# A change to a kernel

A Trainium2 kernel in raw Bass. Each change is traced through the code before it is run; then its result is given, and at the end why.

## The inputs

From the reference program:

~~~python
D_MODEL = 1024
BATCH = 1
SEQ = 1024
DEPTH = 2
D_CONV = 512
CONV_WIDTH = 31
N_HEADS = 8
D_HEAD_OUT = 64
D_ATTN = N_HEADS * D_HEAD_OUT
D_MIX = D_CONV + D_ATTN
Q_LORA = 256
KV_LORA = 128
N_IDX_HEADS = 8
D_IDX = 64
TOPK_MAX = 256
N_BUCKETS = 32
MAX_DISTANCE = 128
Q_BLOCK = 128
EPS = 1e-6
SPLIT_SIZES = (D_CONV, D_CONV, D_CONV, Q_LORA, KV_LORA, D_IDX, N_IDX_HEADS, D_ATTN)
D_IN_PROJ = sum(SPLIT_SIZES)
DEPTH_2 = 1
D_RG = D_MODEL
RG_BLOCK_W = 256
RG_BLOCKS = D_RG // RG_BLOCK_W
CONV_W = 4
RG_C = 8.0
HG_EXPAND = 128
HG_HEADS = D_MODEL // HG_EXPAND
HG_DK = HG_EXPAND
HG_DV = D_MODEL // HG_HEADS
HG_CHUNK = 32
F_MIN = 1e-30
D_FF = 4 * D_MODEL
NORM_EPS = 1e-6
SPLIT_SIZES_2 = (D_RG, D_RG, HG_HEADS * HG_DK, HG_HEADS * HG_DK, HG_HEADS * HG_DV, HG_HEADS * HG_DV, D_MODEL, D_MODEL)
D_IN = sum(SPLIT_SIZES_2)
SPLIT_POINTS = tuple(np.cumsum(SPLIT_SIZES_2)[:-1].tolist())
_drawn_inputs = setup_inputs
def setup_inputs(seed=0):
    out = dict(first_inputs(seed))
    for name, value in second_inputs(seed + 1).items():
        if name != "x":
            out[name + "_2"] = value
    return out
def setup_inputs(seed=0):
    import zlib
    import numpy as np
    out = dict(_drawn_inputs(seed))
    spreads = {}
    factors = {'conv_b': 2.841,
     'conv_ln_b': 3.891,
     'q_norm_g': 3.692,
     'norm_mix_2': 3.859,
     'b_r_2': 55.567,
     'b_i_2': 28.669,
     'hg_norm_2': 23.253,
     'norm_mlp_2': 12.406,
     'norm_final_2': 7.409,
     'conv_b_2': 5.228}
    for name, (base, spread) in spreads.items():
        noise = np.random.default_rng([zlib.crc32(name.encode()), seed]).standard_normal(out[name].shape)
        drawn = base * np.exp(spread * noise) if base else spread * noise
        out[name] = __import__('jax').numpy.asarray(drawn.astype(out[name].dtype))
    for name, factor in factors.items():
        out[name] = (out[name] * factor).astype(out[name].dtype)
    return out
~~~

## The kernel

This version passes the check below. Parts that the changes do not touch are left out, as marked.

~~~python
from contextlib import ExitStack
import concourse.bass as bass
import concourse.mybir as mybir
import numpy as np
F32, BF16, I32 = mybir.dt.float32, mybir.dt.bfloat16, mybir.dt.int32
ALU, ACT, AX = mybir.AluOpType, mybir.ActivationFunctionType, mybir.AxisListType
P = 128
DC = 512
T = 1024
NT = T // P
D = 1024
KT = D // P
LAYERS = 2
NH = 8
# ... lines 15 to 21 left out
NEG = -3.0e38
# ... lines 23 to 36 left out
SEVEN = [n for n, (l, c) in enumerate(CHUNKS) if l == 2 and c[:-1] in B_CHUNKS and c[:-1] != "ri" and c not in ("xa0", "f0", "q0")]
# ... lines 38 to 52 left out
    big = 16 + (np.log(nf / np.float32(16)) / np.float32(np.log(8.0)) * np.float32(16)).astype(np.int32)
# ... lines 54 to 69 left out
def build(nc, ap, events):
    ctx = ExitStack()
    with ctx:
# ... lines 73 to 82 left out
        s_conv_act = ctx.enter_context(nc.semaphore("conv_act"))
# ... lines 84 to 99 left out
        s_ht_hi = ctx.enter_context(nc.semaphore("ht_hi"))
# ... lines 101 to 103 left out
        s_lmax = ctx.enter_context(nc.semaphore("lmax"))
        s_nf_in = ctx.enter_context(nc.semaphore("nf_in"))
        s_out = [ctx.enter_context(nc.semaphore(f"out{i}")) for i in range(2)]
        s_prob = ctx.enter_context(nc.semaphore("prob"))
        s_pt_hi = ctx.enter_context(nc.semaphore("pt_hi"))
        s_pt_lo = ctx.enter_context(nc.semaphore("pt_lo"))
        s_qt_hi = ctx.enter_context(nc.semaphore("qt_hi"))
# ... lines 111 to 134 left out
        s_turn = ctx.enter_context(nc.semaphore("turn"))
# ... lines 136 to 140 left out
        s_weigh = ctx.enter_context(nc.semaphore("weigh"))
# ... lines 142 to 157 left out
        readers = (s_act_setup, s_c_out, s_p_out, s_conv_act, s_conv_dve, s_dve_setup, s_dve_step, s_found, s_gemm, s_hf, s_hf_act, s_hgrn_act, s_hgrn_dve, s_ht_lo, s_latent_act, s_latent_dve, s_lmax, s_v_lo, s_pt_lo, s_qt_lo, s_read_act, s_relu, s_ya_lo, s_turn, s_weigh, s_x_sum, s_x_y, s_ya)
# ... lines 159 to 161 left out
        def mark(sem, *what, by=1):
            counts[sem.name] = counts.get(sem.name, 0) + by
            assert (sem.name, *what) not in seen, (sem.name, what)
            seen[(sem.name, *what)] = counts[sem.name]
            return by
        def also(sem, *what):
            seen[(sem.name, *what)] = counts[sem.name]
        def when(sem, *what):
            return events[(sem.name, *what)] if events else 1
        con = sb("con", [P, NCON])
        ident, ones, reverse = con[:, 0:128], con[:, 128:256], con[:, 256:384]
        reverse_b = sb("reverse_b", [P, P], BF16)
        relb = sb("relb", [32, NH])
# ... lines 175 to 188 left out
        toep_hi = arena[:, tail + 256:tail + 1280].bitcast(BF16).rearrange("p (h j) -> p h j", h=NH)
        toep_lo = arena[:, tail + 1280:tail + 2304].bitcast(BF16).rearrange("p (h j) -> p h j", h=NH)
        gate_row = arena[:, tail + 2304:tail + 4352].rearrange("p (l d) -> p l d", l=2)
        def fl(at, n):
            assert at + n <= AR, (at, n, AR)
            return arena[:, at:at + n]
# ... lines 195 to 198 left out
        big = [psum("big0", [P, 1024]), psum("big1", [P, 1024])]
# ... lines 200 to 206 left out
        pools = {"big": two[0:2], "q": [(big[i // 2][:, i % 2 * 512:i % 2 * 512 + 512], (i,)) for i in (2, 3, 0, 1)], "t": one[0:2], "o": one[2:4], "c": one[0:3], "pt": one[0:3], "ov": one[3:4], "f": one[3:4], "c2": two[2:4], "mlp": two, "u": one[0:1], "p2": one[1:2], "p5": one[2:3]}
# ... lines 208 to 222 left out
        def tile(pool, *what):
            return pools[pool][slot[what]][0]
# ... lines 225 to 229 left out
        def span(n):
            if n in SEVEN_AT:
                return SEVEN_AT[n] % 2 * 7 * PART, 7 * PART
            if CHUNKS[n] == (2, "q0"):
# ... lines 234 to 267 left out
        at = 4096 + NG * XW
# ... lines 269 to 272 left out
        at += 5120
        QI = [bf(at + 512 * h, 1024) for h in range(NH)]
        ADA = fl(at, 4096).rearrange("p (r k n) -> p r k n", r=4, k=2)
        YC = fl(at, 4096).rearrange("p (i c) -> p i c", i=PH)
        LN_T = [bf(at, 4096).rearrange("p (c t) -> p c t", c=4), bf(at + 2048, 4096).rearrange("p (c t) -> p c t", c=4)]
        QT = [[bf(at + 1024 * i, 1024).rearrange("p (h t) -> p h t", h=NH), bf(at + 1024 * i + 512, 1024).rearrange("p (h t) -> p h t", h=NH)] for i in range(2)]
        PT = [[bf(at + 2048 + 1024 * i, 1024), bf(at + 2048 + 1024 * i + 512, 1024)] for i in range(2)]
        at += 4096
        SC = fl(at, 4224)
        TOEP = fl(at, 2048).rearrange("p (h j) -> p h j", h=NH)
# ... lines 283 to 289 stand in the diff
        at += 2048
        GR = [fl(at, 512), fl(at + 512, 512)]
        RBC = fl(at, 1024)
        at += 1024
        HF = [fl(at, 512), fl(at + 512, 512)]
        at += 1024
        at += 256
        B1_END = at
        assert B1_END <= tail
        TBS = range(2, NT)
        ON_ACT = (NT - 4, NT - 3)
        sc_at = [0, 0]
        for tb in range(2, NT):
# ... lines 303 to 305 left out
        for tb in range(3, NT):
# ... lines 307 to 314 left out
        cb = [PB[1].rearrange("p (k m) -> p k m", k=KT), HFW.rearrange("p (k m) -> p k m", k=KT)]
# ... lines 316 to 321 left out
        def mask_of(tb):
            return causal[:, P:2 * P] if tb == 0 else causal[:, :] if tb == 1 else score[tb]
        def s_(at, n=1):
            return small[:, at:at + n]
        S_SSQ, S_RSTD, S_SSQ2, S_RSTD2, S_GS, S_W, S_NMX = 0, 8, 16, 24, 32, 96, 160
        S_CNT, S_KEEP, S_T, S_C, S_EPS = 168, 176, 184, 240, 248
        S_SUM8, S_RIN8 = 200, 216
        GSL = [s_(S_GS + 16 * i, 16) for i in range(4)]
# ... lines 330 to 393 left out
        def _(sp):
# ... lines 395 to 429 left out
            sp.dma_start(TOEP, bass.AP(AP_["rb"].tensor, 0, [[1, P], [384, NH], [1, 2 * P]])).then_inc(s_toep_in, mark(s_toep_in, by=16))
# ... lines 431 to 433 left out
            for n in range(RAW_RING, len(CHUNKS)):
                weights(n)
                if n == CHUNK_AT[(0, "wg1")]:
                    sp.wait_ge(s_ht_lo, when(s_ht_lo, "all", 0))
# ... lines 438 to 446 left out
                if n == CHUNK_AT[(1, "wg1")]:
                    sp.wait_ge(s_ht_lo, when(s_ht_lo, "all", 1))
                    sp.dma_start(CBROW, AP_["conv_b"][1:2, :].partition_broadcast(P)).then_inc(s_cb_in, mark(s_cb_in, 1, by=16))
                for l in range(LAYERS):
                    if n == (l + 1) * len(L_CHUNKS) + 1:
                        sp.wait_ge(s_weigh, when(s_weigh, "ov", l, NT - 1, NH - 1))
                        sp.wait_ge(s_turn, when(s_turn, "all", l, NT - 1, NH - 1))
# ... lines 454 to 474 left out
        def _(pool):
            pool.memset(causal[:, :], 0.0).then_inc(s_causal_zero, mark(s_causal_zero))
            pool.wait_ge(s_causal_zero, when(s_causal_zero))
            pool.affine_select(causal[:, P:2 * P], causal[:, P:2 * P], pattern=[[-1, P]], compare_op=ALU.is_ge, fill=-NEG, base=0, channel_multiplier=1).then_inc(s_causal_set, mark(s_causal_set))
            for n in range(len(CHUNKS)):
# ... lines 480 to 482 left out
                if n in SEVEN_AT:
                    if n == SEVEN[0]:
                        pool.wait_ge(s_ht_lo, when(s_ht_lo, "all", 2))
# ... lines 486 to 513 left out
                if CHUNKS[n][1].startswith("up") and int(CHUNKS[n][1][2:]) in STRASSEN:
# ... lines 515 to 517 left out
                    if j == STRASSEN[0]:
                        pool.wait_ge(s_ht_lo, when(s_ht_lo, "all", 3))
# ... lines 520 to 548 left out
        def _(pe):
            def gemm_f(l, name, ct, key, rhs=hT, kts=KT, cols=None, pool="big", cw=256, N=T, between=None):
# ... lines 551 to 554 left out
                for half in range(N // 512):
# ... lines 556 to 585 left out
            def transpose_x(l):
                for half in range(2):
                    for j in range(4):
                        pe.wait_ge(s_xn, when(s_xn, l, half * 4 + j))
                    for kp in range(4):
                        g = take(pe, "big", "hx", l, half, kp)
                        for kk in range(2):
                            for j in range(4):
                                k = 2 * kp + kk
                                ins = pe.transpose(g[:, kk * 512 + j * P:kk * 512 + (j + 1) * P],
                                                   X_TOK[:, half * 4 + j, k * P:(k + 1) * P], ident)
                        ins.then_inc(s_gemm, mark(s_gemm, "hx", l, half, kp))
                        ada_pieces(l, 1)
            def turn_x(l, half, kps):
# ... lines 600 to 602 left out
                for kp in kps:
                    g = take(pe, "c2", "hx", l, half, kp)
                    for kk in range(2):
                        for j in range(4):
                            k = 2 * kp + kk
                            ins = pe.transpose(g[:, kk * 512 + j * P:kk * 512 + (j + 1) * P],
                                               x_tok(l)[:, half * 4 + j, k * P:(k + 1) * P], ident)
# ... lines 610 to 656 left out
            def gates_by_token(l, c, turn=None):
                pe.wait_ge(s_w_split, when(s_w_split, CHUNK_AT[(l, f"g{c + 2}")]))
                w = chunk(l, f"g{c + 2}", KT)
                for tp in range(4):
                    for q in range(3 if turn and tp == 3 else 0):
                        turn(q)
                    g = take(pe, "big", "gt", l, c, tp)
                    for j in range(2):
                        t0 = (2 * tp + j) * P
                        for k in range(KT):
                            ins = mm3(pe, g[:, j * 512:j * 512 + 256], [x[:, k, t0:t0 + P] for x in hT],
                                      [x[:, k, :] for x in w], k == 0, k == KT - 1)
                            if turn and tp == 3 and (KT * j + k) % 3 == 2:
                                turn(3 + (KT * j + k) // 3)
# ... lines 671 to 686 left out
            def conv_turn(l, half):
                for jh in range(2):
                    pe.wait_ge(s_conv_dve, when(s_conv_dve, "glu", l, half, jh))
                for q in range(4 * half, 4 * half + 4):
                    g = take(pe, "c", "xt", l, q)
                    for i in range(4):
                        ins = pe.transpose(g[:, i * P:(i + 1) * P], GLU[:, 4 * q + i, :, :].rearrange("p j c -> p (j c)"), ident)
# ... lines 694 to 705 left out
            def normed_turn(l, q):
# ... lines 707 to 710 left out
                for i in range(4):
                    ins = pe.transpose(g[:, i * P:(i + 1) * P], YC[:, 4 * ih + i, ct * P:(ct + 1) * P], ident)
# ... lines 713 to 721 left out
            for i in range(16):
# ... lines 723 to 726 left out
                if i == 7:
                    pe.wait_ge(s_hot_in, when(s_hot_in))
                    pe.wait_ge(s_relb_in, when(s_relb_in))
                    pe.matmul(take(pe, "t", "bias")[0:NH, 0:384], relb[:, :], hot[:, :], start=True, stop=True).then_inc(s_turn, mark(s_turn, "bias"))
            pe.wait_ge(s_con_in, when(s_con_in))
            for l in range(LAYERS):
                if l:
                    first_gemm(l, "cq", [("cq", l, 0), ("cq", l, 1)])
                else:
                    transpose_x(l)
                    pe.wait_ge(s_ht_lo, when(s_ht_lo, "all", l))
# ... lines 738 to 756 left out
                ins.then_inc(s_turn, mark(s_turn, "wi", l))
# ... lines 758 to 769 left out
                for tb in range(2, NT):
                    N = (tb + 1) * P
                    for h in range(NH):
                        g = take(pe, "big", "s", l, tb, h)
                        for c0 in range(0, N, 512):
                            c1 = min(N, c0 + 512)
# ... lines 776 to 819 left out
                steps = [(tb, h) for tb in range(NT) for h in range(NH)]
                def queries(tb):
                    g = take(pe, "big", "qt", l, tb)
                    for h in range(NH):
# ... lines 824 to 827 left out
                def logits(tb, h):
                    N = (tb + 1) * P
                    pe.wait_ge(s_qt_lo, when(s_qt_lo, l, tb))
                    g = take(pe, "big", "lg", l, tb, h)
                    near = max(0, N - 2 * P)
                    q = [x[:, h, :] for x in QT[tb % 2]]
                    cuts = sorted({0, near, N} | {512} if N > 512 else {0, near, N})
                    for c0, c1 in zip(cuts, cuts[1:]):
                        mm3(pe, g[:, c0:c1], q, [x[:, c0:c1] for x in KVT], True, c0 < near)
                        if c0 >= near:
                            b0 = c0 - (N - 2 * P)
                            pe.matmul(g[:, c0:c1], reverse_b[:, :], toep_hi[:, h, b0:b0 + c1 - c0], start=False, stop=False)
                            ins = pe.matmul(g[:, c0:c1], reverse_b[:, :], toep_lo[:, h, b0:b0 + c1 - c0], start=False, stop=True)
                    ins.then_inc(s_gemm, mark(s_gemm, "lg", l, tb, h))
                def turn(tb, h):
                    pe.wait_ge(s_prob, when(s_prob, l, tb, h))
# ... lines 844 to 850 stand in the diff
                    g = take(pe, "big", "v", l, s)[:, 0:512]
                    mm3(pe, g, [x[:, s * P:(s + 1) * P] for x in KVT], [x[:, 0, 0:512] for x in uv], True, True).then_inc(s_turn, mark(s_turn, "v", l, s))
                def weigh(tb, h):
                    if h == 0:
                        pe.wait_ge(s_v_lo, when(s_v_lo, l, tb))
                        take(pe, "ov", "o", l, tb)
                    pe.wait_ge(s_pt_lo, when(s_pt_lo, l, tb, h))
                    g = tile("ov", "o", l, tb)[:, h * 64:(h + 1) * 64]
                    for s in range(tb + 1):
                        ins = mm3(pe, g, [x[:, s * P:(s + 1) * P] for x in PT[h % 2]], [x[:, s, h * 64:(h + 1) * 64] for x in VAL], s == 0, s == tb)
                    ins.then_inc(s_weigh, mark(s_weigh, "ov", l, tb, h))
                def turn_y(tb):
                    pe.wait_ge(s_ya, when(s_ya, l, tb))
                    g = take(pe, "big", "yt", l, tb)
                    for c in range(4):
                        ins = pe.transpose(g[:, c * P:(c + 1) * P], YR[tb % 2][:, c * P:(c + 1) * P], ident)
                    ins.then_inc(s_gemm, mark(s_gemm, "yt", l, tb))
# ... lines 868 to 886 stand in the diff
                            chunk_used(l, "uv", s_turn)
                def first_two(part, g):
                    pe.wait_ge(s_conv_dve, when(s_conv_dve, "yc_lo", l, 3))
                    for t in range(2):
                        for c in range(2):
                            pe.wait_ge(s_w_split, when(s_w_split, CHUNK_AT[(l, f"oc{c}")]))
                            part(t, g[t], 0, c)
                    pe.wait_ge(s_ya_lo, when(s_ya_lo, l, 1))
                    for c in range(2):
# ... lines 896 to 934 left out
            for b in range(4):
                if b == 0:
# ... lines 937 to 941 left out
                    pe.wait_ge(s_w_split, when(s_w_split, CHUNK_AT[(2, "q0")]))
                    gemm_f(2, "q0", 0, ("q", 0, 0))
                    gemm_f(2, "q0", 1, ("q", 0, 1))
                    chunk_used(2, "q0", s_gemm)
# ... lines 946 to 949 left out
                def hgrn(c, st):
# ... lines 951 to 963 left out
                    elif st == "tr":
                        pe.wait_ge(s_hgrn_dve, when(s_hgrn_dve, "lvl", b, c, 6))
                        for half in range(2):
                            g = take(pe, "t", "hs", *key, half)
                            for s in range(4):
                                t0 = (half * 4 + s) * P
                                ins = pe.transpose(g[:, s * P:(s + 1) * P], KF[c][:, t0:t0 + P], ident)
# ... lines 971 to 1086 left out
        def _(act):
            def ht_half(l, half):
                act.wait_ge(s_dve_setup, when(s_dve_setup, "gain", l))
                pairs = [(h, kp) for h in range(2) for kp in range(4)]
                for i in range(4 * half, 4 * half + 4):
# ... lines 1092 to 1095 left out
                    if l >= LAYERS:
                        for kk in (k - 1, k):
                            act.activation(ht_hi[:, kk, half * 512:(half + 1) * 512], g[:, kk % 2 * 512:kk % 2 * 512 + 512], ACT.Identity,
                                           scale=GSL[l][:, 8 + kk:9 + kk], bias=GSL[l][:, kk:kk + 1]).then_inc(s_ht_hi, mark(s_ht_hi, l, half, kk))
# ... lines 1100 to 1102 left out
                    act.activation(HF[k % 4], g[:, 512:1024], ACT.Identity, scale=GSL[l][:, 8 + k:9 + k], bias=GSL[l][:, k:k + 1]).then_inc(s_hf_act, mark(s_hf_act, l, half, k))
# ... lines 1104 to 1108 left out
            def tok_norm(l, i, src, col_ssq, col_rstd, name, junk=HFW):
                act.activation(junk, src, ACT.Square, accum_out=s_(col_ssq + i)).then_inc(s_sq, mark(s_sq, name, l, i))
                act.wait_ge(s_sq, when(s_sq, name, l, i))
                act.activation(s_(col_rstd + i), s_(col_ssq + i), ACT.Sqrt, scale=1.0 / D, bias=s_(S_EPS)).then_inc(s_rms, mark(s_rms, name, l, i))
            act.wait_ge(s_vec_in, when(s_vec_in))
            act.wait_ge(s_dve_setup, when(s_dve_setup, "eps"))
            act.activation(s_(S_C, 8), v_("c", 0, 8), ACT.Silu).then_inc(s_act_setup, mark(s_act_setup, "c_act"))
            act.activation(SCOL[:, 32:40], v_("lam", 0, 8), ACT.Abs).then_inc(s_act_setup, mark(s_act_setup, "lam_abs"))
            def square_x(half):
                for i in range(4 * half, 4 * half + 4):
# ... lines 1119 to 1121 left out
                    act.activation(HFW, X_TOK[:, i, :], ACT.Square, accum_out=s_(S_SSQ2 + i)).then_inc(s_sq, mark(s_sq, "x", 0, i))
                act.wait_ge(s_sq, when(s_sq, "x", 0, 4 * half + 3))
                act.activation(s_(S_RSTD2 + 4 * half, 4), s_(S_SSQ2 + 4 * half, 4), ACT.Sqrt, scale=1.0 / D, bias=s_(S_EPS)).then_inc(s_rms, mark(s_rms, "x", 0, half))
            square_x(0)
            act.wait_ge(s_turn, when(s_turn, "bias"))
            act.activation(bias_row, tile("t", "bias")[0:NH, 0:384], ACT.Copy, scale=-1.0).then_inc(s_act_setup, mark(s_act_setup, "bias_row"))
            freed(s_act_setup, "bias")
            square_x(1)
            for l in range(LAYERS):
                if l:
                    ht_half(l, 1)
                if l == 0:
                    act.wait_ge(s_dve_setup, when(s_dve_setup, "gain", l))
                    pairs = [(half, kp) for half in range(2) for kp in range(4)]
                    for i, (half, kp) in enumerate(pairs):
# ... lines 1137 to 1140 left out
                        act.activation(HF[k % 4], tile("big", "hx", l, half, kp)[:, 512:1024], ACT.Identity, scale=GSL[l][:, 8 + k:9 + k], bias=GSL[l][:, k:k + 1]).then_inc(s_hf_act, mark(s_hf_act, l, half, k))
# ... lines 1142 to 1146 left out
                if l == 0:
# ... lines 1148 to 1151 left out
                    act.activation(SCOL[:, 32:40], SCOL[:, 32:40], ACT.Exp, scale=-1.0).then_inc(s_act_setup, mark(s_act_setup, "lam_exp"))
                    act.activation(LB, LB, ACT.Exp).then_inc(s_act_setup, mark(s_act_setup, "lb_exp"))
# ... lines 1154 to 1160 left out
                    g = tile("big", "cq", l, k)
# ... lines 1162 to 1167 left out
                act.activation(KVSQ, tile("big", "kv", l)[:, :], ACT.Square).then_inc(s_latent_act, mark(s_latent_act, "kv_sq", l))
                act.activation(RAW, tile("big", "kv", l)[:, :], ACT.Copy).then_inc(s_latent_act, mark(s_latent_act, "kv_raw", l))
                freed(s_latent_act, "kv", l)
                act.wait_ge(s_gemm, when(s_gemm, "cqs", l))
                act.activation(SQ[:, T:2 * T], tile("big", "cqs", l)[:, :], ACT.Sqrt, scale=1.0 / 256, bias=s_(S_EPS)).then_inc(s_latent_act, mark(s_latent_act, "cq_rms", l))
                freed(s_latent_act, "cqs", l)
                act.wait_ge(s_gemm, when(s_gemm, "ki", l))
                act.activation(RB, tile("big", "ki", l)[:, :], ACT.Copy).then_inc(s_latent_act, mark(s_latent_act, "ki_raw", l))
                act.activation(KID[0], tile("big", "ki", l)[:, :], ACT.Copy).then_inc(s_latent_act, mark(s_latent_act, "ki_hi", l))
# ... lines 1177 to 1181 left out
                act.activation(RMS, tile("big", "kvs", l)[:, :], ACT.Sqrt, scale=1.0 / 128, bias=s_(S_EPS)).then_inc(s_latent_act, mark(s_latent_act, "kv_rms", l))
# ... lines 1183 to 1186 left out
                                   tile("big", "wg", l, half, jh)[:, :].rearrange("p (j g c) -> p j g c", j=4, g=16), ACT.Sigmoid).then_inc(s_read_act, mark(s_read_act, "wg", l, half, jh))
# ... lines 1188 to 1205 left out
                    act.activation(GC[ct], tile("big", "g", l, ct)[:, :], ACT.Silu).then_inc(s_read_act, mark(s_read_act, "g", l, ct))
# ... lines 1207 to 1215 left out
                    act.activation(buf, tile("big", "gt", l, c, tp)[:, :].rearrange("p (j c) -> p j c", j=2)[:, :, 0:256], ACT.Silu).then_inc(s_read_act, mark(s_read_act, "gt", l, c, tp))
# ... lines 1217 to 1221 left out
                    act.activation(QI[2 * n][0:64, :], tile("big", "qi", l, n)[0:64, :], ACT.Copy).then_inc(s_latent_act, mark(s_latent_act, "qi_hi", l, 2 * n))
                    act.activation(QI[2 * n + 1][64:128, :], tile("big", "qi", l, n)[64:128, :], ACT.Copy).then_inc(s_latent_act, mark(s_latent_act, "qi_hi", l, 2 * n + 1))
# ... lines 1224 to 1226 left out
                steps = [(tb, h) for tb in TBS for h in range(NH)]
                for i, (tb, h) in enumerate(steps):
                    N = (tb + 1) * P
# ... lines 1230 to 1232 left out
                    act.activation(PB[i % 2][:, 0:N], tile("big", "s", l, tb, h)[:, 0:N], ACT.Relu).then_inc(s_relu, mark(s_relu, l, i))
# ... lines 1234 to 1258 left out
                for bit in range(30, -1, -1):
                    beside(30 - bit)
                    act.wait_ge(s_cand, when(s_cand, l, bit))
                    for j in ON_ACT:
                        tb = TBS[j]
                        ins = act.activation(is_over[tb], score[tb], ACT.Sign, scale=-1.0, bias=smalli[:, 8 + j:9 + j].bitcast(F32), accum_out=s_(S_CNT + j))
# ... lines 1265 to 1273 left out
                act.activation(LRSTD, MV[:, :, 1], ACT.Sqrt, bias=s_(S_EPS)).then_inc(s_conv_act, mark(s_conv_act, "ln_rms", l))
                def normed(ih):
                    act.wait_ge(s_stats, when(s_stats, "shift", l))
                    for i in range(4 * ih, 4 * ih + 4):
                        act.activation(YC[:, i, :], YC[:, i, :], ACT.Identity, scale=LRSTD[:, i:i + 1], bias=LSHIFT[:, i:i + 1]).then_inc(s_conv_act, mark(s_conv_act, "ln_z", l, i))
                def swished(ct, ih):
                    act.wait_ge(s_gemm, when(s_gemm, "zt", l, ct, ih))
                    act.activation(ACTED[:, ct, :].rearrange("p (m i) -> p i m", i=PH)[:, 4 * ih:4 * ih + 4, :], tile("c", "zt", l, ct, ih)[:, :].rearrange("p (i m) -> p i m", i=4), ACT.Silu,
                                   scale=v_("ln_g", l * 4 + ct), bias=v_("ln_b", l * 4 + ct)).then_inc(s_conv_act, mark(s_conv_act, "ln_y", l, ct, ih))
# ... lines 1283 to 1301 left out
                steps = [(tb, h) for tb in range(NT) for h in range(NH)]
                n = len(steps)
                def queries(tb):
                    act.wait_ge(s_gemm, when(s_gemm, "qt", l, tb))
                    if tb >= 2:
                        act.wait_ge(s_gemm, when(s_gemm, "lg", l, tb - 2, NH - 1))
                    act.activation(QT[tb % 2][0], tile("big", "qt", l, tb)[:, :].rearrange("p (h t) -> p h t", h=NH), ACT.Copy,
                                   scale=-float(P) ** (-0.5)).then_inc(s_qt_hi, mark(s_qt_hi, l, tb))
                def values_high(s):
                    act.wait_ge(s_turn, when(s_turn, "v", l, s))
# ... lines 1312 to 1320 stand in the diff
                        tb = steps[i][0]
# ... lines 1322 to 1334 stand in the diff
                    if i < n:
                        tb, h = steps[i]
                        N = (tb + 1) * P
# ... lines 1338 to 1344 stand in the diff
                    if i == 5:
                        ht_half(l + 1, 0)
                    act.wait_ge(s_gemm, when(s_gemm, "y", l, i))
                    tok_norm(l, i, tile("big", "y", l, i)[:, :], S_SSQ, S_RSTD, "y", PB[0])
                    act.wait_ge(s_xnew, when(s_xnew, l, i))
                    tok_norm(l + 1, i, XB[i], S_SSQ2, S_RSTD2, "x", PB[0])
            def evac(out, func, *key, pool="big", **kw):
                act.wait_ge(s_gemm, when(s_gemm, *key))
                act.activation(out, tile(pool, *key)[:, :], func, **kw).then_inc(s_read_act, mark(s_read_act, *key))
                freed(s_read_act, *key)
# ... lines 1355 to 1407 left out
            def forget_0(c):
                act.wait_ge(s_gemm, when(s_gemm, "f", 0, c))
                g = tile("big", "f", 0, c)
                act.activation(FG[c], g[:, :], ACT.Sigmoid).then_inc(s_hgrn_act, mark(s_hgrn_act, "f_in", 0, c))
                act.activation(KF[c], g[:, :], ACT.Sigmoid, scale=-1.0).then_inc(s_hgrn_act, mark(s_hgrn_act, "k_in", 0, c))
                freed(s_hgrn_act, "f", 0, c)
            def tanh_r(b, m):
                act.wait_ge(s_read_act, when(s_read_act, "r", b, m))
                act.activation((KT_, TH[1])[m], R_[m], ACT.Tanh, scale=SP8[:, 2 * b + m:2 * b + m + 1]).then_inc(s_rg_act, mark(s_rg_act, "th", b, m))
            def forget(b, c):
                act.activation(KF[c], FG[c], ACT.Sigmoid, scale=-1.0).then_inc(s_hgrn_act, mark(s_hgrn_act, "k_in", b, c))
# ... lines 1419 to 1440 left out
            def mean_log(b, c):
                for half in range(2):
                    act.wait_ge(s_hgrn, when(s_hgrn, b, c, "ss", half))
                    act.activation(KT_[:, half * 512:(half + 1) * 512], tile("t", "hs", b, c, "ss", half)[:, :], ACT.Ln, scale=1.0 / P, bias=s_(S_EPS)).then_inc(s_hgrn_act, mark(s_hgrn_act, "o_ln", b, c, half))
# ... lines 1445 to 1448 left out
            def root_power(b, c):
                act.wait_ge(s_hgrn_act, when(s_hgrn_act, "o_ln", b, c, 1))
                act.activation(KT_, KT_, ACT.Exp, scale=-0.5).then_inc(s_hgrn_act, mark(s_hgrn_act, "o_rms", b, c))
            act.wait_ge(s_ht_lo, when(s_ht_lo, "all", 2))
            for b in range(4):
# ... lines 1454 to 1513 left out
                for n in range(2):
                    evac(R_[n], ACT.Sigmoid, "r", b, n, bias=v_("b_r", 2 * b + n))
# ... lines 1516 to 1523 left out
                    evac(IT[n], ACT.Sigmoid, "i", b, n, bias=v_("b_i", 2 * b + n))
# ... lines 1525 to 1527 left out
                    act.activation(R_[n], R_[n], ACT.Exp, scale=NSP8[:, 2 * b + n:2 * b + n + 1]).then_inc(s_rg_act, mark(s_rg_act, "a", b, n))
# ... lines 1529 to 1553 left out
            for i in range(NT):
# ... lines 1555 to 1559 left out
                act.activation(JNK, XR[i], ACT.Square, accum_out=s_(S_SSQ2 + i)).then_inc(s_sq, mark(s_sq, "m", 3, i))
                act.wait_ge(s_sq, when(s_sq, "m", 3, i))
                act.activation(s_(S_RSTD2 + i), s_(S_SSQ2 + i), ACT.Sqrt, scale=1.0 / D, bias=s_(S_EPS)).then_inc(s_rms, mark(s_rms, "x", 3, i))
# ... lines 1563 to 1612 left out
            for i in range(NT):
# ... lines 1614 to 1618 left out
                act.activation(JNK_END, XR[i], ACT.Square, accum_out=s_(S_SSQ + i)).then_inc(s_sq, mark(s_sq, "f", 4, i))
                act.wait_ge(s_sq, when(s_sq, "f", 4, i))
                act.activation(s_(S_RSTD + i), s_(S_SSQ + i), ACT.Sqrt, scale=1.0 / D, bias=s_(S_EPS)).then_inc(s_rms, mark(s_rms, "f", 4, i))
        @block.vector
        def _(dve):
# ... lines 1624 to 1628 left out
            dve.memset(s_(S_EPS), EPS).then_inc(s_dve_setup, mark(s_dve_setup, "eps"))
            step(dve.memset(small[:, S_GS + 32:S_GS + 64], 0.0))
            dve.wait_ge(s_act_setup, when(s_act_setup, "c_act"))
            dve.tensor_copy(cb[0], s_(S_C, 8).unsqueeze(2).broadcast_to((P, 8, P))).then_inc(s_dve_setup, mark(s_dve_setup, "cb", 0))
            dve.wait_ge(s_con_in, when(s_con_in))
            dve.tensor_copy(reverse_b[:, :], reverse).then_inc(s_dve_setup, mark(s_dve_setup, "reverse_b"))
            def columns(l, n):
# ... lines 1636 to 1639 left out
                    g, own = tile("big", "ada", 0, n // 2)[:, n % 2 * 512:(n % 2 + 1) * 512], RBC[:, 0:512]
                own = own.rearrange("p (q c) -> p q c", q=4)
                step(dve.tensor_tensor(own, g.rearrange("p (q c) -> p q c", q=4), ident.unsqueeze(1).broadcast_to((P, 4, P)), ALU.mult))
# ... lines 1643 to 1646 left out
                step(dve.tensor_reduce(s_(S_T + 4 * n, 4), own, AX.X, ALU.add))
            def gains(l):
                step(dve.tensor_tensor(GSL[l], s_(S_T, 16), v_("b_ada", l * 24, 16), ALU.add))
# ... lines 1650 to 1660 left out
            def rstd(name, l, i, col):
                dve.wait_ge(s_rms, when(s_rms, name, l, i))
                step(dve.reciprocal(s_(col + i), s_(col + i)))
            def normalise(l, i, src):
                rstd("x", l, i, S_RSTD2)
                dve.tensor_scalar(x_tok(l)[:, i, :], src, s_(S_RSTD2 + i), None, ALU.mult).then_inc(s_xn, mark(s_xn, l, i))
            def ht_half(l, half):
# ... lines 1668 to 1694 left out
                if half:
                    also(s_ht_lo, "all", l)
            def ht_part(l):
# ... lines 1698 to 1702 left out
                        g = tile("big", "hx", l, half, kp)
# ... lines 1704 to 1716 left out
                also(s_ht_lo, "all", l)
# ... lines 1718 to 1742 left out
            def scale_x(half):
                dve.wait_ge(s_rms, when(s_rms, "x", 0, half))
                step(dve.reciprocal(s_(S_RSTD2 + 4 * half, 4), s_(S_RSTD2 + 4 * half, 4)))
                for i in range(4 * half, 4 * half + 4):
                    dve.tensor_scalar(X_TOK[:, i, :], X_TOK[:, i, :], s_(S_RSTD2 + i), None, ALU.mult).then_inc(s_xn, mark(s_xn, 0, i))
# ... lines 1748 to 1754 left out
            for l in range(LAYERS):
# ... lines 1756 to 1763 left out
                if l == 0:
                    gate_sum(0)
                    dve.wait_ge(s_ht_lo, when(s_ht_lo, "all", 0))
                    dve.tensor_copy(cb[1], s_(S_C, 8).unsqueeze(2).broadcast_to((P, 8, P))).then_inc(s_dve_setup, mark(s_dve_setup, "cb", 1))
# ... lines 1768 to 1784 left out
                dve.wait_ge(s_turn, when(s_turn, "wi", l))
                dve.tensor_scalar(s_(S_W, 64), tile("c", "wi", l)[:, 0:64], float(NH ** (-0.5) * 64 ** (-0.5)), None, ALU.mult).then_inc(s_latent_dve, mark(s_latent_dve, "w_idx", l))
# ... lines 1787 to 1789 left out
                    dve.tensor_tensor(QI[2 * n][64:128, :], tile("big", "qi", l, n)[0:64, :], QI[2 * n][0:64, :], ALU.subtract)
                    dve.wait_ge(s_latent_act, when(s_latent_act, "qi_hi", l, 2 * n + 1))
                    dve.tensor_tensor(QI[2 * n + 1][0:64, :], tile("big", "qi", l, n)[64:128, :], QI[2 * n + 1][64:128, :], ALU.subtract).then_inc(s_latent_dve, mark(s_latent_dve, "qi_lo", l, n))
# ... lines 1793 to 1795 left out
                steps = [(tb, h) for tb in TBS for h in range(NH)]
                dve.wait_ge(s_latent_dve, when(s_latent_dve, "w_idx", l))
                dve.wait_ge(s_causal_set, when(s_causal_set))
                for i, (tb, h) in enumerate(steps):
                    N = (tb + 1) * P
                    w = s_(S_W + tb * 8 + h)
                    dve.wait_ge(s_relu, when(s_relu, l, i))
                    if h == 0:
# ... lines 1804 to 1806 left out
                        dve.tensor_scalar(score[tb], PB[i % 2][:, 0:N], w, None, ALU.mult).then_inc(s_acc, mark(s_acc, l, i))
                        dve.wait_ge(s_acc, when(s_acc, l, i))
                        step(dve.tensor_tensor(score[tb][:, N - P:N], score[tb][:, N - P:N], causal[:, P:2 * P], ALU.subtract))
                    else:
                        dve.wait_ge(s_acc, when(s_acc, l, i - 1))
                        dve.scalar_tensor_tensor(score[tb], PB[i % 2][:, 0:N], w, score[tb], ALU.mult, ALU.add).then_inc(s_acc, mark(s_acc, l, i))
# ... lines 1813 to 1816 left out
                cnt = s_(S_CNT, nb)
                on_dve = [j for j in range(nb) if j not in ON_ACT]
                a0, a1 = ON_ACT[0], ON_ACT[-1] + 1
                def count(thr, op=ALU.is_ge, which=range(nb)):
                    for j in which:
                        tb = TBS[j]
                        ins = dve.tensor_scalar(is_over[tb], score[tb], thr(j), 0.0, op, ALU.add, accum_out=cnt[:, j:j + 1])
# ... lines 1824 to 1828 left out
                    dve.tensor_tensor(x, tile("big", "wv", l, half, jh)[:, :].rearrange("p (j g c) -> p j g c", j=4, g=16), x, ALU.mult).then_inc(s_conv_dve, mark(s_conv_dve, "glu", l, half, jh))
# ... lines 1830 to 1869 left out
                    dve.tensor_tensor(GC[n], tile("big", "pw2", l, n)[:, :], GC[n], ALU.mult).then_inc(s_conv_dve, mark(s_conv_dve, "yc", l, n))
# ... lines 1871 to 1967 left out
                step(dve.tensor_scalar(s_(S_KEEP, nb), cnt, -1.0, TOPK + 0.5, ALU.mult, ALU.add))
                def choose(tb, *parts):
                    j, N = tb - TBS[0], (tb + 1) * P
                    thr = f_end[:, j:j + 1].bitcast(F32)
                    eq, run = PB[0][:, 0:N], PB[1][:, 0:N]
# ... lines 1973 to 1976 left out
                    if 2 in parts:
                        step(dve.scalar_tensor_tensor(eq, run, s_(S_KEEP + j), eq, ALU.is_le, ALU.mult))
                    if 3 in parts:
                        step(dve.scalar_tensor_tensor(eq, score[tb], thr, eq, ALU.is_gt, ALU.add))
                    if 4 in parts:
                        step(dve.tensor_scalar(score[tb], eq, -1.0, NEG, ALU.add, ALU.mult))
# ... lines 1983 to 2005 left out
                steps = [(tb, h) for tb in range(NT) for h in range(NH)]
                n = len(steps)
                def queries(tb):
                    dve.wait_ge(s_qt_hi, when(s_qt_hi, l, tb))
                    dve.scalar_tensor_tensor(QT[tb % 2][1], tile("big", "qt", l, tb)[:, :].rearrange("p (h t) -> p h t", h=NH), -float(P) ** (-0.5),
                                             QT[tb % 2][0], ALU.mult, ALU.subtract).then_inc(s_qt_lo, mark(s_qt_lo, l, tb))
                    freed(s_qt_lo, "qt", l, tb)
                def turned_lo(tb, h, q0):
                    m = min(tb + 1, q0 + 4) - q0
                    dve.wait_ge(s_pt_hi, when(s_pt_hi, l, tb, h, q0))
                    dve.tensor_tensor(PT[h % 2][1][:, q0 * P:(q0 + m) * P], tile("pt", "pt", l, tb, h, q0)[:, 0:m * P], PT[h % 2][0][:, q0 * P:(q0 + m) * P], ALU.subtract).then_inc(s_pt_lo, mark(s_pt_lo, l, tb, h, q0))
                    freed(s_pt_lo, "pt", l, tb, h, q0)
                def values_low(s):
                    dve.wait_ge(s_v_hi, when(s_v_hi, l, s))
                    dve.tensor_tensor(VAL[1][:, s, :], tile("big", "v", l, s)[:, 0:512], VAL[0][:, s, :], ALU.subtract).then_inc(s_v_lo, mark(s_v_lo, l, s))
# ... lines 2021 to 2055 stand in the diff
                        dve.wait_ge(s_weigh, when(s_weigh, "ov", l, tb, NH - 1))
                        if tb >= 2:
                            dve.wait_ge(s_gemm, when(s_gemm, "yt", l, tb - 2))
                        step(dve.tensor_tensor(YR[tb % 2].rearrange("p (h d) -> p h d", h=NH), tile("ov", "o", l, tb).rearrange("p (h d) -> p h d", h=NH),
                                               rin.unsqueeze(2).broadcast_to((P, NH, 64)), ALU.mult))
                        freed_by_step("o", l, tb)
                        dve.wait_ge(s_gr_in[tb % 2], when(s_gr_in[tb % 2], l, tb))
                        dve.tensor_tensor(YR[tb % 2], YR[tb % 2], GR[tb % 2], ALU.mult).then_inc(s_ya, mark(s_ya, l, tb))
                def residual(i):
                    rstd("y", l, i, S_RSTD)
                    step(dve.scalar_tensor_tensor(X_TOK[:, i, :], tile("big", "y", l, i)[:, :], s_(S_RSTD + i), gate_row[:, l, :], ALU.mult, ALU.mult))
# ... lines 2067 to 2083 left out
            dve.wait_ge(s_ht_lo, when(s_ht_lo, "all", 2))
# ... lines 2085 to 2182 left out
            for b in range(4):
# ... lines 2184 to 2207 left out
                def hgrn(c, st):
                    key = (b, c, st)
                    if st == "diag":
                        for half in range(2):
# ... lines 2212 to 2214 left out
                            dve.copy_predicated(PTT[:, half * 512:(half + 1) * 512].rearrange("p (s t) -> p s t", s=4), ident.bitcast(I32).unsqueeze(1).broadcast_to((P, 4, P)), tile("t", "hs", *key, half)[:, :].rearrange("p (s t) -> p s t", s=4)).then_inc(s_hgrn_dve, mark(s_hgrn_dve, "pt2", *key, half))
# ... lines 2216 to 2299 left out
                dve.tensor_tensor(XR[i], XR[i], tile("big", "y", 2, i)[:, :], ALU.add).then_inc(s_x_y, mark(s_x_y, "x", i))
# ... lines 2301 to 2372 left out
            def finish(i):
# ... lines 2374 to 2376 left out
                step(dve.reciprocal(s_(S_RSTD + i), s_(S_RSTD + i)))
                if i >= 2:
                    dve.wait_ge(s_out[i % 2], when(s_out[i % 2], i - 2))
                dve.scalar_tensor_tensor(FO[i % 2], XR[i], s_(S_RSTD + i), NF, ALU.mult, ALU.mult).then_inc(s_fin, mark(s_fin, i))
# ... lines 2381 to 2414 left out
        at = 0
# ... lines 2416 to 2466 left out
    at = {c: i * D for i, c in enumerate(["xa", "ga", "q", "f", "v", "gg", "ma", "mb"])}
# ... lines 2468 to 2483 left out
def kernel(**inputs):
# ... lines 2485 to 2488 left out
    for _ in range(2):
# ... lines 2490 to 2494 left out
        ap["rb"] = nc.dram_tensor("rb", (NH, 384), F32, kind="Internal").ap()
# ... lines 2496 to 2499 left out
~~~

## The check

Each version is built for the chip and then run in the instruction-level simulator with its race detector on. The run must end, and the outputs must be finite and agree with the reference within bounds. A version can fail by a data race, a semaphore race, a deadlock, NaN or inf, wrong values, a read of memory that it has not written, or a refusal by the build. The simulator fills memory that was never written with NaN and refuses most reads of bytes that still belong to an earlier tile. The race detector takes semaphore waits and drains, with what follows from them, as order. Queue order serves between TensorE's matmuls and transposes, except in the row-tile case below; on another engine it does not order a compute instruction's write after an earlier compute instruction's read, whatever the distance. It also counts as data races, when nothing orders them, two engines on one PSUM bank and 32-partition quadrant, reads included; two matmuls from different row tiles of one tiling mode into one bank and quadrant; and two Pool instructions in which different Q7 cores both read or both write the same 16 partitions, the cores being counted from each operand's start partition. A wait on an engine's compute instruction covers its earlier compute instructions. Most reads of SBUF or PSUM bytes last written under another tensor's name are refused, padding included.

## Change 1, to the kernel above

~~~diff
--- before.py
+++ after.py
@@ -283,7 +283,7 @@
         SQ, RB, RAW = fl(at, 2048), fl(at + 2048, 1024), fl(at + 3072, 1024)
         RMS, KVSQ = fl(0, 1024), fl(1024, 1024)
         at += 4224
-        PB = [fl(at, 1024), fl(at + 1024, 1024)]
+        PB = [fl(at, 1024), fl(at + 1024, 1024), fl(11392, 1024)]
         hot = arena[0:32, at:at + 384]
         bias_row = arena[0:NH, at + 512:at + 896]
         CQ_RAW = fl(at, 2048).rearrange("p (k t) -> p k t", k=2)
@@ -844,7 +844,7 @@
                     for q0 in range(0, tb + 1, 4):
                         g = take(pe, "pt", "pt", l, tb, h, q0)
                         for s in range(q0, min(tb + 1, q0 + 4)):
-                            ins = pe.transpose(g[:, (s - q0) * P:(s - q0 + 1) * P], PB[h % 2][:, s * P:(s + 1) * P], ident)
+                            ins = pe.transpose(g[:, (s - q0) * P:(s - q0 + 1) * P], PB[(tb * NH + h) % 3][:, s * P:(s + 1) * P], ident)
                         ins.then_inc(s_turn, mark(s_turn, "pt", l, tb, h, q0))
                     also(s_turn, "all", l, tb, h)
                 def values(s):
@@ -868,19 +868,19 @@
                 n = len(steps)
                 queries(0)
                 values(0)
-                for i in range(n + 6):
-                    if 6 <= i and steps[i - 6][1] == NH - 1:
-                        turn_y(steps[i - 6][0])
+                for i in range(n + 7):
+                    if 7 <= i and steps[i - 7][1] == NH - 1:
+                        turn_y(steps[i - 7][0])
                     if i < n:
                         logits(*steps[i])
                         if steps[i][1] == 3 and steps[i][0] < NT - 1:
                             queries(steps[i][0] + 1)
                             if steps[i][0] == NT - 2:
                                 chunk_used(l, "uq", s_gemm)
-                    if 3 <= i < n + 3:
-                        weigh(*steps[i - 3])
-                    if 1 <= i <= n:
-                        turn(*steps[i - 1])
+                    if 4 <= i < n + 4:
+                        weigh(*steps[i - 4])
+                    if 2 <= i < n + 2:
+                        turn(*steps[i - 2])
                     if i < n and steps[i][1] == 5 and steps[i][0] < NT - 1:
                         values(steps[i][0] + 1)
                         if steps[i][0] == NT - 2:
@@ -1312,9 +1312,9 @@
                     act.activation(VAL[0][:, s, :], tile("big", "v", l, s)[:, 0:512], ACT.Copy).then_inc(s_v_hi, mark(s_v_hi, l, s))
                 queries(0)
                 values_high(0)
-                for i in range(n + 6):
-                    if 6 <= i and steps[i - 6][1] == NH - 1:
-                        tb = steps[i - 6][0]
+                for i in range(n + 7):
+                    if 7 <= i and steps[i - 7][1] == NH - 1:
+                        tb = steps[i - 7][0]
                         act.wait_ge(s_gemm, when(s_gemm, "yt", l, tb))
                         act.activation(ht_hi[:, 4:8, tb * P:(tb + 1) * P], tile("big", "yt", l, tb)[:, 0:512].rearrange("p (c t) -> p c t", c=4), ACT.Copy).then_inc(s_ya_hi, mark(s_ya_hi, l, tb))
                     if i < n and steps[i][1] == 0:
@@ -1322,13 +1322,13 @@
                         if tb >= 2:
                             act.wait_ge(s_ya, when(s_ya, l, tb - 2))
                         act.dma_start(GR[tb % 2], AP_["gt"][tb]).then_inc(s_gr_in[tb % 2], mark(s_gr_in[tb % 2], l, tb, by=16))
-                    if 2 <= i < n + 2:
-                        tb, h = steps[i - 2]
+                    if 3 <= i < n + 3:
+                        tb, h = steps[i - 3]
                         for q0 in range(0, tb + 1, 4):
                             m = min(tb + 1, q0 + 4) - q0
                             act.wait_ge(s_turn, when(s_turn, "pt", l, tb, h, q0))
-                            if i >= 4:
-                                act.wait_ge(s_weigh, when(s_weigh, "ov", l, *steps[i - 4]))
+                            if i >= 5:
+                                act.wait_ge(s_weigh, when(s_weigh, "ov", l, *steps[i - 5]))
                             act.activation(PT[h % 2][0][:, q0 * P:(q0 + m) * P], tile("pt", "pt", l, tb, h, q0)[:, 0:m * P], ACT.Copy).then_inc(s_pt_hi, mark(s_pt_hi, l, tb, h, q0))
                     if 1 <= i <= n and steps[i - 1][1] == 5 and steps[i - 1][0] < NT - 1:
                         values_high(steps[i - 1][0] + 1)
@@ -1338,7 +1338,7 @@
                         act.wait_ge(s_lmax, when(s_lmax, l, tb, h))
                         if h == 0 and tb >= 2:
                             act.wait_ge(s_ya, when(s_ya, l, tb - 2))
-                        act.activation(PB[h % 2][:, 0:N], PB[h % 2][:, 0:N], ACT.Exp, scale=-1.0, bias=s_(S_NMX + h % 2), accum_out=s_(S_SUM8 + tb % 2 * 8 + h)).then_inc(s_prob, mark(s_prob, l, tb, h))
+                        act.activation(PB[i % 3][:, 0:N], PB[i % 3][:, 0:N], ACT.Exp, scale=-1.0, bias=s_(S_NMX + i % 3), accum_out=s_(S_SUM8 + tb % 2 * 8 + h)).then_inc(s_prob, mark(s_prob, l, tb, h))
                         if h == 3 and tb < NT - 1:
                             queries(tb + 1)
                 for i in range(NT):
@@ -2021,35 +2021,35 @@
                     freed(s_v_lo, "v", l, s)
                 queries(0)
                 values_low(0)
-                for i in range(n + 6):
-                    if 6 <= i and steps[i - 6][1] == NH - 1:
-                        tb = steps[i - 6][0]
+                for i in range(n + 7):
+                    if 7 <= i and steps[i - 7][1] == NH - 1:
+                        tb = steps[i - 7][0]
                         dve.wait_ge(s_ya_hi, when(s_ya_hi, l, tb))
                         dve.tensor_tensor(ht_lo[:, 4:8, tb * P:(tb + 1) * P], tile("big", "yt", l, tb)[:, 0:512].rearrange("p (c t) -> p c t", c=4), ht_hi[:, 4:8, tb * P:(tb + 1) * P], ALU.subtract).then_inc(s_ya_lo, mark(s_ya_lo, l, tb))
                         freed(s_ya_lo, "yt", l, tb)
                     if 3 <= i < 7:
                         gated_low(i - 3)
-                    if 2 <= i < n + 2 and steps[i - 2][0] >= 4:
-                        turned_lo(*steps[i - 2], 0)
+                    if 3 <= i < n + 3 and steps[i - 3][0] >= 4:
+                        turned_lo(*steps[i - 3], 0)
+                    if 1 <= i <= n and steps[i - 1][1] == 5 and steps[i - 1][0] < NT - 1:
+                        values_low(steps[i - 1][0] + 1)
                     if i < n:
                         tb, h = steps[i]
                         N = (tb + 1) * P
                         dve.wait_ge(s_gemm, when(s_gemm, "lg", l, tb, h))
-                        if i >= 2:
-                            dve.wait_ge(s_turn, when(s_turn, "all", l, *steps[i - 2]))
-                        dve.tensor_tensor_reduce(PB[h % 2][:, 0:N], tile("big", "lg", l, tb, h)[:, 0:N], mask_of(tb), 1.0, -NEG, ALU.add, ALU.min,
-                                                 s_(S_NMX + h % 2)).then_inc(s_lmax, mark(s_lmax, l, tb, h))
+                        if i >= 3:
+                            dve.wait_ge(s_turn, when(s_turn, "all", l, *steps[i - 3]))
+                        dve.tensor_tensor_reduce(PB[i % 3][:, 0:N], tile("big", "lg", l, tb, h)[:, 0:N], mask_of(tb), 1.0, -NEG, ALU.add, ALU.min,
+                                                 s_(S_NMX + i % 3)).then_inc(s_lmax, mark(s_lmax, l, tb, h))
                         freed(s_lmax, "lg", l, tb, h)
-                    if 1 <= i <= n and steps[i - 1][1] == 5 and steps[i - 1][0] < NT - 1:
-                        values_low(steps[i - 1][0] + 1)
-                    if 2 <= i < n + 2:
-                        tb, h = steps[i - 2]
+                    if 3 <= i < n + 3:
+                        tb, h = steps[i - 3]
                         turned_lo(tb, h, 4 if tb >= 4 else 0)
                         also(s_pt_lo, l, tb, h)
                     if i < n and steps[i][1] == 3 and steps[i][0] < NT - 1:
                         queries(steps[i][0] + 1)
-                    if 4 <= i < n + 4 and steps[i - 4][1] == NH - 1:
-                        tb = steps[i - 4][0]
+                    if 5 <= i < n + 5 and steps[i - 5][1] == NH - 1:
+                        tb = steps[i - 5][0]
                         rin = s_(S_RIN8 + tb % 2 * 8, 8)
                         dve.wait_ge(s_prob, when(s_prob, l, tb, NH - 1))
                         step(dve.reciprocal(rin, s_(S_SUM8 + tb % 2 * 8, 8)))
~~~

### Trace

1. The diff, hunk by hunk.
   - Setup: `PB` gains `fl(11392, 1024)`, arena words 11392 to 12415.
   - PE `turn`: source becomes `PB[(tb * NH + h) % 3]`.
   - PE loop: n + 7 trips; `turn_y` lags 7, `weigh` 4, `turn` 2.
   - ACT, first part: `yt` copy lags 7, `PT` high copy lags 3, its `s_weigh` wait names `steps[i - 5]`.
   - ACT Exp: `PB[i % 3]`, bias `S_NMX + i % 3`.
   - DVE: `yt` low half lags 7, `turned_lo` 3, output scaling 5; `values_low` moves ahead of the row maximum; the `"all"` wait names `steps[i - 3]`.

2. Do the indices agree? `steps` lists (tb, h) with h innermost, so step i has tb * 8 + h = i, and all three engines use the same i % 3. Step 0 uses PB[0], step 35 PB[2], step 63 PB[0]. The bias columns are 160, 161, 162; `S_W` fills 96 to 159 and `S_CNT` starts at 168. Column 162 is clear of both.

3. Reuse of PB and the bias. The maximum for step i waits `s_turn "all"` of step i - 3, whose transposes waited `s_prob` of that step. So Exp(i - 3) has read its bias and PB slot, and PE has read PB, before the overwrite. For i = 0 to 2 there is no earlier user in this loop. PB[0] and PB[1] were first written at i = 0 and 1 before the change too, behind the same `lg` waits.

4. What lives at 11392? The definitions around lines 269 to 272, and the values of `NG` and `XW`, are left out. The printed lines only give `at = 4096 + NG * XW`, a later `at += 5120`, and then the QI/QT/PT block. The GLU view, 32 groups of eight phases by sixteen channels, suggests NG = 32; XW = 132 would be 128 columns plus four of padding. Then the 5120 words start at 8320, QT starts at 13440, and the new buffer is words 3072 to 4095 of that block, aligned to a whole 1024-word part. A part such as `KID`, two bf16 halves of 1024, would be dead once the index scores are done. This is inference: the layout does not appear, and no printed line proves or refutes an overlap with a live buffer.

5. If that part is a score-phase buffer, is the reuse ordered? The first write is DVE at i = 2, behind `s_gemm "lg"` of step 2, which is issued on PE after all score matmuls and so covers their reads. In layer 1, ACT's next `KID[0]` write waits `s_gemm "ki"`, a PE instruction after every layer 0 transpose. Both directions have a wait, under that inference.

6. `PT` reuse. ACT trip i writes `PT[(i - 3) % 2]`, last read by weigh of step i - 5, exactly the waited step. At i = 3 and 4 the two buffers are first used. At i = n + 2 the wait names step n - 3, which exists. DVE writes the low half only after `s_pt_hi`, so the same wait covers it.

7. Pool `"big"` has two slots; does the changed order lock? At trips with h = 6 and an older row block done, say i = 14, PE takes lg(12), lg(13), v(2), yt(0), lg(14). v(2) takes lg(12)'s slot and yt(0) lg(13)'s. lg(14) takes v(2)'s slot, so it needs `values_low(2)`. DVE runs that in trip 14 before `dve.wait_ge(s_gemm, when(s_gemm, "lg", l, tb, h))`. Left in the old position it would have waited on lg(14) itself; the move breaks that cycle.

8. Other waits before that `values_low(2)`: `s_ya_hi` of block 0, and ACT's trip 14. ACT waits yt(0), which needs lmax(13) and `s_ya(0)`. The latter comes from DVE trip 12, since 12 - 5 = 7. ACT then copies PT for step 11: turn(11) is PE trip 13 and weigh(9) is PE trip 13. Then `values_high(2)` needs v(2), also PE trip 13. None depends on lg(14).

9. The queries slot. At h = 3, say i = 11, the order is lg(11), qt, lg(12), lg(13), and lg(13) needs qt freed. DVE frees it at the end of trip 11, after ACT's trip 11 Exp and `queries`. That needs lg(11), already issued. No loop forms here.

10. The `"pt"` pool has three slots and takes two tiles per step once tb >= 4. Step j's second tile reuses step j - 1's first. PE does turn(j) in trip j + 2 after lg(j + 2); DVE frees the tile in its trip j + 2 with `turned_lo(*steps[i - 3], 0)` before the maximum. Its ACT copy needs turn(j - 1) and weigh(j - 3), both PE trip j + 1. The first tile reuses step j - 2's second, freed in DVE trip j + 1.

11. `"ov"` has one slot. weigh(tb, 0) is PE trip 8tb + 4; the old tile is freed in DVE trip 8tb + 4, because (8tb - 1) + 5 = 8tb + 4. Before it in that trip, DVE needs lg(8tb + 4), which PE issues earlier in the same trip, and turn(8tb + 1), from PE trip 8tb + 3. The scaling waits weigh(8tb - 1), also PE trip 8tb + 3. It just fits.

12. Sums, gates and the tail. Exp at h = 0 and, with its own wait, the `GR` load each wait `s_ya(tb - 2)`, produced in DVE trip 8tb - 4, so `S_SUM8` and `GR` are not overwritten early. The last trips are i = 65 for turn, 67 for weigh, 68 for scaling and 70 for turn_y, all within n + 7 = 71. Around the last two blocks the big order is lg(60), lg(61), yt(6), lg(62), lg(63); lg(63) takes yt(6)'s slot, freed at the start of DVE trip 62. After the loop ACT writes junk to PB[0], now also step 63's buffer, but first waits `s_gemm "y"`, which on PE follows turn(63).

13. PSUM banks under the moved `values_low`: it reads v's slot after `s_v_hi`, and `freed(s_v_lo, ...)` guards the next matmul there. The pools keep their tiles. `gated_low`'s operands are left out; its order relative to the maximum is not changed.

14. Weighing. The waits shift consistently, and the one slot cycle that the new lag would create is opened by the moved `values_low`. The riskiest access is PB[2] at 11392: its ordering before first use follows from the `"lg"` wait and its reuse from the `"all"` wait on step i - 3, while its exclusivity rests on unseen layout. Were it live, wrong values or a race would follow. The printed lines give no fault, so the forecast is that the check will be passed.

Verdict before the run: it passes the check (chance of passing: 77 in 100).

### Result

The version passed the check. It also gave the right result on a Trainium2 chip.

## Why change 1 passed

A near version deadlocked:

~~~text
DeadlockException: Deadlock detected!
simulate(): machine quiescent with 37 timeline(s) still parked — deadlock:
  core 0 I-226: parked on SemWait { wait: SyncWait { sync_type: semaphore, id: 172, ant_name: Some("w_split"), wait_mode: sem_ge_imm, wait_value: Some(28), wait_reg: None }, receive_overhead_ns: 0 }
  core 0 I-24248: parked on SemWait { wait: SyncWait { sync_type: semaphore, id: 134, ant_name: Some("lmax"), wait_mode: sem_ge_imm, wait_value: Some(15), wait_reg: None }, receive_overhead_ns: 8 }
[cut]
~~~

From that version to this one:

~~~diff
--- before.py
+++ after.py
@@ -2032,4 +2032,6 @@
                     if 3 <= i < n + 3 and steps[i - 3][0] >= 4:
                         turned_lo(*steps[i - 3], 0)
+                    if 1 <= i <= n and steps[i - 1][1] == 5 and steps[i - 1][0] < NT - 1:
+                        values_low(steps[i - 1][0] + 1)
                     if i < n:
                         tb, h = steps[i]
@@ -2041,6 +2043,4 @@
                                                  s_(S_NMX + i % 3)).then_inc(s_lmax, mark(s_lmax, l, tb, h))
                         freed(s_lmax, "lg", l, tb, h)
-                    if 1 <= i <= n and steps[i - 1][1] == 5 and steps[i - 1][0] < NT - 1:
-                        values_low(steps[i - 1][0] + 1)
                     if 3 <= i < n + 3:
                         tb, h = steps[i - 3]
~~~

The easiest place to break was slot reuse in pool `"big"`, which has two slots (`two[0:2]`). With `turn_y` moved to lag 7, PE takes lg(12), lg(13), v(2), yt(0), lg(14). lg(14) therefore takes v(2)'s slot, which only `freed(s_v_lo, "v", l, s)` releases, after `values_low(2)`. At lag 6, yt(0) came before lg(13), so lg(14) took lg(13)'s slot.

This version runs `values_low(steps[i - 1][0] + 1)` before `dve.wait_ge(s_gemm, when(s_gemm, "lg", l, tb, h))`, so the slot is freed in trip 14. The near version ran it after the row maximum. There DVE waits for lg(14), and PE waits for the release that DVE gives only afterwards.

The message fits. `s_lmax` rises once per step, so `wait_value: Some(15)` asks for step 14, likely ACT before its Exp. The PE and DVE waits are in the cut part, so that pair is likely, not printed. The `w_split` wait is likely a consequence. The rule comes from the code: a release must not sit behind a wait on the instruction that needs it.

The trace in hindsight. Step 7 decided it, and recounting agrees: steps[13] is (1, 5), so v(2) is taken in trip 13; yt(0) comes at 7 + 7 = 14, and lg(14) falls on v(2)'s slot. The near version's deadlock at `lmax` 15 supports its claim about the old position. Step 8's waits recount too, as do the slot counts in steps 9 to 11.

Steps 4 and 5 rested on a guess about left-out layout at word 11392. The result settles that no harmful overlap showed in the check or the chip's result; what occupied those words stays unprinted. Step 12's claim that `"y"` follows turn(63) also leans on left-out PE lines.

To carry over. When a software pipeline's lag changes, write out the new order in which the producer takes slots of each shared pool, and check that the consumer releases each slot before it waits on the instruction that takes that slot again.
